# A change to a kernel

A Trainium2 kernel in raw Bass. Each change is traced through the code before it is run; then its result is given, and at the end why.

## The inputs

From the reference program:

~~~python
D_MODEL = 1024
BATCH = 1
SEQ = 512
DEPTH = 1
CHUNK = 64
QBLK = 128
ATT_HEADS = 16
ATT_HEAD_DIM = 64
ATT_WIDTH = ATT_HEADS * ATT_HEAD_DIM
POOL_WINDOWS = (2, 4, 8, 16)
POOL_GROUPS = len(POOL_WINDOWS)
POOL_WIDTH = D_MODEL
POOL_GROUP_DIM = POOL_WIDTH // POOL_GROUPS
SSM_EXPAND = 2
SSM_INNER = SSM_EXPAND * D_MODEL
SSM_HEAD_DIM = 64
SSM_HEADS = SSM_INNER // SSM_HEAD_DIM
SSM_GROUPS = 4
SSM_HEADS_PER_GROUP = SSM_HEADS // SSM_GROUPS
SSM_STATE = 128
SSM_CONV = 4
SSM_CONV_DIM = SSM_INNER + 2 * SSM_GROUPS * SSM_STATE
N_BRANCHES = 3
N_EXPERTS = 16
N_EXPERT_GROUPS = 4
EXPERTS_PER_GROUP = N_EXPERTS // N_EXPERT_GROUPS
TOP_K = 2
EXPERT_DFF = 512
MOE_BLOCK = 256
DEEPNORM_ALPHA = (2 * DEPTH) ** 0.25
DEEPNORM_BETA = (8 * DEPTH) ** -0.25
LN_EPS = 1e-5
RMS_EPS = 1e-6
IN_SPLITS = (ATT_WIDTH, ATT_WIDTH, ATT_WIDTH, ATT_HEADS, POOL_WIDTH,
             SSM_INNER, SSM_CONV_DIM, SSM_HEADS, N_BRANCHES * D_MODEL)
IN_WIDTH = sum(IN_SPLITS)
DEPTH_2 = 2
def setup_inputs(seed=0):
    out = dict(first_inputs(seed))
    for name, value in second_inputs(seed + 1).items():
        if name != "x":
            out[name + "_2"] = value
    return out
def setup_inputs(seed=0):
    import zlib
    import numpy as np
    out = dict(_drawn_inputs(seed))
    spreads = {}
    factors = {'b_forget': 44.68,
     'pool_scale': 3.384,
     'conv_b': 8.0,
     'd_skip': 6.687,
     'ssm_norm_w': 3.836,
     'b_ada': 2.943,
     'ln_ffn_b': 2.697,
     'mla_q_norm_2': 8.0,
     'mla_kv_norm_2': 8.0,
     'ssm_log_dt_2': 61.976,
     'ssm_a_re_2': 64.0,
     'ssm_a_im_2': 55.736,
     'ssm_b_re_2': 64.0,
     'ssm_b_im_2': 64.0,
     'ssm_c_re_2': 64.0,
     'ssm_c_im_2': 64.0,
     'ssm_b_glu_2': 64.0,
     'mlp_b1_2': 8.0,
     'mlp_b2_2': 6.092,
     'mod_mix_b_2': 8.0,
     'mod_ffn_b_2': 5.072,
     'ln_mix_b_2': 3.735,
     'ln_ffn_b_2': 3.889}
    for name, (base, spread) in spreads.items():
        noise = np.random.default_rng([zlib.crc32(name.encode()), seed]).standard_normal(out[name].shape)
        drawn = base * np.exp(spread * noise) if base else spread * noise
        out[name] = __import__('jax').numpy.asarray(drawn.astype(out[name].dtype))
    for name, factor in factors.items():
        out[name] = (out[name] * factor).astype(out[name].dtype)
    return out
~~~

## The kernel

This version passes the check below. Parts that the changes do not touch are left out, as marked.

~~~python
from contextlib import ExitStack, contextmanager
import math
import concourse.bass as bass
from concourse import mybir
# ... lines 5 to 10 stand in the diff
P = 128
D = 1024
KD = D // P
T = 512
TB = T // P
STRIP = 512
FT = STRIP // P
HALF = STRIP // 2
HT = HALF // P
HEADS, HD = 16, 64
G_SSM, R_SSM, P_SSM, N_SSM = 4, 8, 64, 128
SSM_INNER = G_SSM * R_SSM * P_SSM
KG = SSM_INNER // G_SSM // P
KI = SSM_INNER // P
CONV = 4
XBC_TILES = (SSM_INNER + 2 * G_SSM * N_SSM) // P
Q0, K0, V0 = 0, D, 2 * D
F0 = 3 * D
U0 = F0 + HEADS
Z0 = U0 + D
XBC0 = Z0 + SSM_INNER
B0 = XBC0 + SSM_INNER
C0 = B0 + G_SSM * N_SSM
DT0 = XBC0 + XBC_TILES * P
GATE0 = DT0 + G_SSM * R_SSM
IN_WIDTH = GATE0 + 3 * D
POOL_WINDOWS = (2, 4, 8, 16)
PAD = max(POOL_WINDOWS)
NE, EG, DFF = 16, 4, 512
KE = DFF // P
TOP = 2
SPILL = (TOP * T - NE) // P
NBLK = NE + SPILL + 1
ALPHA_1 = 2 ** 0.25
LN_EPS, RMS_EPS = 1e-5, 1e-6
MLA_HEADS, NOPE, ROPE, VD = 8, 128, 64, 128
QL, KVL = 256, 128
GC, STATE = 16, 64
S5_GROUPS = D // GC
S5_TILES = S5_GROUPS * STATE // P
DF2 = 4 * D
K2 = DF2 // P
ALPHA_2 = 4 ** 0.25
NEG = -1e30
ALIGN = 512
TWO_PI = 2 * math.pi
PI_SAFE = 3.1415925
PI_A = 6.28125
PI_B = 0.0019350051879882812
PI_C = TWO_PI - PI_A - PI_B
ROUND = 12582912.0
S5_CHUNK = 8
S5_CHUNKS = T // S5_CHUNK
S5_HALF = S5_CHUNK // 2
VECTORS = [
    ("c", 8), ("b_ada", 48), ("pool_scale", 8), ("conv_b", 24), ("ssm_norm_w", 16), ("ln_mix_g", 8), ("ln_mix_b", 8),
    ("conv_w", 96), ("ln_ffn_g", 8), ("ln_ffn_b", 8), ("c_2", 8), ("mla_kv_norm_2", 1), ("mla_q_norm_2", 2),
    ("mod_mix_b_2", 48), ("mod_ffn_b_2", 48), ("ssm_a_re_2", 32),
    ("mlp_b1_2", 64), ("mlp_b2_2", 16), ("ssm_a_im_2", 32), ("ssm_d_2", 8), ("ssm_b_glu_2", 8),
    ("ln_mix_g_2", 16), ("ln_mix_b_2", 16), ("ln_ffn_g_2", 16), ("ln_ffn_b_2", 16),
]
def vector_places():
    at, places = 0, {}
    for name, rows in VECTORS:
        if at % P + rows > P:
            at += P - at % P
        places[name] = (at, rows)
# ... lines 78 to 107 left out
    def sb(self, name, shape, dt=F32, stack=None):
        row = 4 * math.prod(shape[1:])
        return (stack or self.stack).enter_context(self.nc.sbuf_tensor(name, shape, dt, align_bytes=ALIGN if row >= ALIGN else 32))
# ... lines 111 to 150 left out
def opening_stage(k, plain, xt, xn, qkv):
# ... lines 152 to 157 left out
    with k.stage("opening", "rows_zeroed", "first_rows", "rows_loaded", *(f"x_loaded{b}" for b in range(TB)), "pool_step", "consts_ready",
                 "first_turned", "params_turned", "params_copied", "block_turned", "x_copied", "summed", "mean_ready", "squared", "log_done",
                 "root_done", "scaled", "n_turned", "n_copied", "exp_done", "silu_step", "silu_done", *(f"strip{n}" for n in range(2 * STRIPS)),
# ... lines 161 to 191 left out
        def _(sp):
# ... lines 193 to 201 left out
            load_rows(sp, later_rows, s["rows_loaded"])
# ... lines 203 to 220 left out
        def _(pe):
# ... lines 222 to 226 left out
            def turn_tile(c):
# ... lines 228 to 231 left out
                for b in range(TB):
                    pe.wait_ge(s["scaled"], b + 1)
# ... lines 234 to 268 left out
            for kk in range(KD):
                if kk == KD - 2:
                    pe.wait_ge(s["rows_loaded"], 16 * len(later_rows))
# ... lines 272 to 283 left out
        def _(act):
# ... lines 285 to 302 left out
            for b in range(TB):
                act.wait_ge(s["mean_ready"], b + 1)
# ... lines 305 to 308 left out
            act.activation(rstd[:], var[:], ACT.Ln, scale=1.0 / D, bias=k.eps_ln[:]).then_inc(s["log_done"], 1)
            act.wait_ge(s["log_done"], 1)
            act.activation(rstd[:], rstd[:], ACT.Exp, scale=-0.5).then_inc(s["root_done"], 1)
# ... lines 312 to 339 left out
        def _(dve):
# ... lines 341 to 367 left out
            for b in range(TB):
                dve.wait_ge(s[f"x_loaded{b}"], 16)
                step(dve.tensor_reduce(total[:, b:b + 1], xt[:, b, :], AX.X, ALU.add))
                dve.tensor_scalar(mean[:, b:b + 1], total[:, b:b + 1], -1.0 / D, None, ALU.mult).then_inc(s["mean_ready"], 1)
# ... lines 372 to 375 left out
            dve.wait_ge(s["mean_ready"], TB)
            dve.wait_ge(s["root_done"], 1)
            for b in range(TB):
                dve.wait_ge(s["block_turned"], b + 1)
                dve.tensor_scalar(xt[:, b, :], xt[:, b, :], mean[:, b:b + 1], rstd[:, b:b + 1], ALU.add, ALU.mult).then_inc(s["scaled"], 1)
# ... lines 381 to 455 left out
class SplitProducts:
    SEMS = ("raw_loaded0", "raw_loaded1", "raw_loaded2", "raw_loaded3", "high_done", "low_done", "half_used", "x_high", "x_low")
    PRIMED = ("low_done", "half_used")
    def __init__(self, k, s, sb, parts=None):
# ... lines 460 to 464 left out
    def load(self, sp, n, src, base=0):
# ... lines 466 to 496 left out
    def __init__(self, k, block, s, sb, w, x=None, then=None, x_parts=None, ahead=None, parts=None):
# ... lines 498 to 570 left out
            turn(n)
            if n >= 1:
                weigh(n - 1)
        weigh(n_units - 1)
    def vector(dve, i):
        base = n_units * i
        step = Steps(dve, s["soft_step"], 2 * base)
        def row_max(n):
            b = units[n][1]
            dve.wait_ge(s["scores_done"], 1 + base + n + 1)
            diagonal = ps[:, n % 3, b * P:(b + 1) * P]
            step(dve.tensor_tensor(diagonal, diagonal, k.future_mask[:], ALU.add))
            if n == 0:
                dve.wait_ge(s["exp_done"], 1 + base)
            dve.tensor_reduce(nmax[:, n:n + 1], ps[:, n % 3, 0:(b + 1) * P], AX.X, ALU.max, negate=True).then_inc(s["max_done"], 1)
        def normalise(n):
            b = units[n][1]
            dve.wait_ge(s["exp_done"], 1 + base + n + 1)
            step(dve.reciprocal(rinv[:, n:n + 1], rsum[:, n:n + 1]))
            row = p_tiles[:, n % 3, 0:(b + 1) * P]
            dve.tensor_scalar(row, row, rinv[:, n:n + 1], None, ALU.mult).then_inc(s["probs_done"], 1)
        row_max(0)
        for n in range(n_units):
            if n + 1 < n_units:
                row_max(n + 1)
            normalise(n)
        return step.n
    def scalar(act, i):
        base = n_units * i
        def exponent(n):
            b = units[n][1]
            act.wait_ge(s["max_done"], base + n + 1)
            if n >= 3:
                act.wait_ge(s["turned"], base + n - 2)
            act.activation(p_tiles[:, n % 3, 0:(b + 1) * P], ps[:, n % 3, 0:(b + 1) * P], ACT.Exp, bias=nmax[:, n:n + 1],
                           accum_out=rsum[:, n:n + 1]).then_inc(s["exp_done"], 1)
        def copy_turned(n):
            b = units[n][1]
            act.wait_ge(s["turned"], base + n + 1)
            if n >= 2:
                act.wait_ge(s["weighed"], 1 + base + n - 1)
            act.activation(pt_tiles[:, n % 2, 0:(b + 1) * P], ps[:, 3 + n % 2, 0:(b + 1) * P], ACT.Copy).then_inc(s["turned_copied"], 1)
        exponent(0)
        for n in range(n_units):
            if n + 1 < n_units:
                exponent(n + 1)
            copy_turned(n)
    return tensor, vector, scalar
SOFTMAX = ("scores_done", "exp_done", "probs_done", "turned", "turned_copied", "weighed", "max_done", "soft_step", "o_copied")
def attention_stage(k, o, scratch, parts, halves, spare):
    ps, w_in = k.ps, k.ins["w_in"][0]
    pairs, duals = HEADS // 2, TB
    UNITS = 2 * duals
    MOD_SLOTS, MOD_HALVES = 3, 6
    MOD_STRIPS, MOD_KD = MOD_HALVES // 2, KD // 2
    MOD_TILES = MOD_STRIPS * FT
    GROUP = 32
    mod_matrices = (k.ins["mod_mix_w_2"], k.ins["mod_ffn_w_2"])
    with k.stage("attention", "bias_loaded", "forget_step", "forget_act", "w_high", "w_low", "proj_done", "proj_copied", "v_turned", "v_copied",
                 "f_summed", "f_stored", "dt_copied", "dt_stored", "f_loaded0", "f_loaded1", "mask_ready", "scores_done", "max_done", "exp_done", "inv_done", "probs_done", "turned", "turned_copied",
                 "weighed", "o_copied", "mod_loaded0", "mod_loaded1", "mod_loaded2", "mod_step", "mod_used", "mod_summed",
                 "mod_rows_copied", "mod_turned", "mod_copied", "late_loaded0", "late_loaded1", "late_loaded2", "late_used", "silu_wide", primed=("w_high", "w_low") * 3 + ("proj_done",)) as (block, s, sb):
        raw, mod_w = k.qkv_raw, k.mod_w
        bias = sb("bias", [HEADS, 1])
        f_v, f_e, f_ln, ones, f_sum = (scratch[0:HEADS, j, :] for j in (0, 1, 2, 3, 7))
        qt, kt = sb("qt", [P, 2, T]), sb("kt", [P, 2, T])
        v = sb("v", [P, 2, TB, P])
# ... lines 638 to 644 stand in the diff
        silu_wide = sb("silu_wide", [P, KD, GROUP])
        late = [m.rearrange("p (k n) -> p k n", k=MOD_KD) for m in (spare, k.w[:, 0, KD // 2 * STRIP:], k.w[:, 1, 0:KD // 2 * STRIP])]
        final = pairs - 1
        @block.sync
        def _(sp):
            k.clear(sp)
            def load_mod(m):
                i, j = m // MOD_HALVES, m % MOD_HALVES
                st, half = (j, 0) if i == final else (j // 2, j % 2)
                if m >= MOD_SLOTS:
                    sp.wait_ge(s["mod_used"], m - MOD_SLOTS + 1)
                sp.dma_start(mod_w[m % MOD_SLOTS], half_strip(i, st, half)).then_inc(s[f"mod_loaded{m % MOD_SLOTS}"], 16)
            def half_strip(i, st, half):
                layer, strip_no = i // (pairs // 2), i % (pairs // 2) * MOD_STRIPS + st
                rows = slice(half * MOD_KD * P, (half + 1) * MOD_KD * P)
                w = mod_matrices[strip_no // (3 * D // STRIP)][layer][rows, :]
                return columns(w, strip_no % (3 * D // STRIP) * STRIP)
            def load_forget(i):
                src = k.forget_store[2 * i:2 * i + 2, :].rearrange("(o h) t -> o h t", o=1).to_broadcast([P, 2, T])
                sp.dma_start(f_rows[:, i % 2], src).then_inc(s[f"f_loaded{i % 2}"], 16)
            sp.dma_start(bias[:], k.ins["b_forget"].rearrange("l h -> h l")).then_inc(s["bias_loaded"], 16)
            for j in range(MOD_SLOTS):
                load_mod(j)
            for dst, name in ((k.dt_bias, "dt_bias"), (k.a_log, "a_log")):
                sp.dma_start(dst[:], k.ins[name].rearrange("l h -> h l"), allow_slow_non_contiguous=True).then_inc(k.small_loaded, 16)
            sp.wait_ge(s["dt_copied"], 1)
            sp.dma_start(k.dt_raw, dt).then_inc(s["dt_stored"], 16)
            sp.wait_ge(s["f_summed"], 1)
            sp.dma_start(k.forget_store, f_sum).then_inc(s["f_stored"], 16)
            sp.wait_ge(s["f_stored"], 16)
            load_forget(0)
            load_forget(1)
            for i in range(pairs):
                for j in range(MOD_HALVES):
                    if i >= 1 and i + 1 < pairs and j == MOD_SLOTS:
                        sp.wait_ge(s["max_done"], UNITS * i)
                        load_forget(i + 1)
                    if j == (MOD_SLOTS if i == 0 else 0) and i + 2 < pairs:
                        sp.wait_ge(s["w_low"], 3 * (i + 1))
                        load_qkv(k, sp, i + 2)
                    if i == final - 1 and j == 0:
                        sp.wait_ge(s["w_low"], 3 * pairs)
                        halves.load(sp, 0)
                    if i == final - 1 and j >= MOD_SLOTS:
                        st = j - MOD_SLOTS
                        sp.dma_start(late[st], half_strip(final, st, 1)).then_inc(s[f"late_loaded{st}"], 16)
                    if MOD_SLOTS <= MOD_HALVES * i + j < MOD_HALVES * final + MOD_SLOTS:
                        load_mod(MOD_HALVES * i + j)
            sp.wait_ge(s["late_used"], 1)
            halves.load(sp, 1)
            halves.load(sp, 2)
            sp.wait_ge(s["mod_summed"], pairs)
            halves.load(sp, 3)
            sp.wait_ge(s["dt_stored"], 16)
        @block.tensor
        def _(pe):
            def project(i, j, first, last):
                bank = (4, 5, 7)[j] if i == 0 else 7
                if first == 0:
                    pe.wait_ge(s["w_low"], 3 * i + j + 1)
                    if i > 0 and j == 0:
                        pe.wait_ge(s["v_copied"], i)
                    elif i > 0:
                        pe.wait_ge(s["proj_copied"], 3 * i + j)
                for kk in range(first, last):
                    for n, (w, x) in enumerate(((0, 0), (0, 1), (1, 0))):
                        mm = pe.matmul(ps[:, bank, :], parts[:, j, w, kk, :], k.hp[:, x, kk, :], start=(kk == 0 and n == 0),
                                       stop=(kk == KD - 1 and n == 2))
# ... lines 713 to 719 left out
            def scores(i, b):
# ... lines 721 to 728 left out
                for hh in range(2):
                    unit = UNITS * i + 2 * b + hh
                    pe.matmul(ps[:, unit % 4, b * P:n], eye[:], mask[:], start=False, stop=True).then_inc(s["scores_done"], 1)
# ... lines 732 to 815 left out
        def _(act):
# ... lines 817 to 859 left out
            act.activation(eye[:], k.ident[:], ACT.Copy).then_inc(s["mask_ready"], 1)
            act.activation(mask[:], k.future_mask[:], ACT.Copy, scale=-1.0).then_inc(s["mask_ready"], 1)
# ... lines 862 to 1843 left out
def residual_stage(k, name, halves, x, x_parts, alpha, gate, mod_rows, first, router):
    ps = k.ps
    base, N = halves.first[name], D // HALF
    norm_sems = [f"norm_{x}" for x in TokenNorm.SEMS]
    with k.stage(name, "x_high", "x_low", "x_scaled", "seventh_done", "evicted", "rows_stored", "router_loaded", "wide_ready", *norm_sems) as (block, s, sb):
# ... lines 1849 to 1876 left out
        def _(act):
            k.sums.copy(act, (0, 2))
            def scaled(first, last):
# ... lines 1880 to 1885 left out
            scaled(0, 4)
            halves.high(act, base + 2)
            scaled(4, KD)
# ... lines 1889 to 1892 left out
            act.wait_ge(norm.s["var_ready"], 1)
            act.activation(norm.rstd, norm.rstd, ACT.Ln, bias=k.eps_ln[:]).then_inc(norm.s["log_done"], 1)
            act.wait_ge(norm.s["log_done"], 1)
            act.activation(rstd, norm.rstd, ACT.Exp, scale=-0.5).then_inc(norm.s["root_done"], 1)
# ... lines 1897 to 1936 left out
class Router:
# ... lines 1938 to 1946 left out
    def widen(self, pool, shift, loaded, done):
# ... lines 1948 to 1951 left out
        for first, col in ((0, shift + KD), (SHIFT, shift)):
# ... lines 1953 to 1984 left out
    def load(self, sp, n, h, e=None):
# ... lines 1986 to 2024 left out
def routing_stage(k, m, mod_rows, router):
# ... lines 2026 to 2030 left out
    with k.stage("routing", "consts_ready", "centred", "x_copied", "x_kept", "n_ready", "rows_ready", "rows_loaded", "wide_loaded", "scaled", "x_ready", "y_turned",
                 "y_scaled", "squared", "logits_done", "bias_ready", "var_ready", "log_done", "root_done", "turn_ready", "pair_ready", "pair_turned",
# ... lines 2033 to 2064 left out
        def _(sp):
# ... lines 2066 to 2068 left out
            sp.dma_start(row_pair, mod_rows[0:2, :]).then_inc(s["rows_loaded"], 16)
# ... lines 2070 to 2104 left out
        def _(pe):
# ... lines 2106 to 2137 left out
            pe.wait_ge(s["rows_loaded"], 16)
# ... lines 2139 to 2166 left out
        def _(act):
# ... lines 2168 to 2173 left out
            def affine(c):
                act.wait_ge(s["scaled"], c + 1)
# ... lines 2176 to 2192 left out
            act.wait_ge(s["var_ready"], 1)
            act.activation(var[:], var[:], ACT.Ln, bias=k.eps_ln[:]).then_inc(s["log_done"], 1)
            act.wait_ge(s["log_done"], 1)
            act.activation(root[:], var[:], ACT.Exp, scale=-0.5).then_inc(s["root_done"], 1)
            act.wait_ge(s["root_done"], 1)
# ... lines 2198 to 2224 left out
        def _(dve):
# ... lines 2226 to 2231 left out
            def scaled(c):
                dve.tensor_tensor(k.x[:, c, :], k.x[:, c, :], rstd, ALU.mult).then_inc(s["scaled"], 1)
# ... lines 2234 to 2238 left out
            def centred(c):
                dve.scalar_tensor_tensor(out=k.x[:, c, :], in0=ps[:, 1, :], scalar=-1.0 / D, in1=k.x[:, c, :], op0=ALU.mult,
                                         op1=ALU.add).then_inc(s["centred"], 1)
            scaled(0)
            centred(4)
            centred(5)
            scaled(1)
            centred(6)
            centred(7)
            for c in range(2, KD):
                if c >= 4:
                    dve.wait_ge(s["centred"], c - 3)
                scaled(c)
# ... lines 2252 to 2263 left out
            dve.scalar_tensor_tensor(out=var[:], in0=var[:], scalar=1.0 / D, in1=square[:], op0=ALU.mult, op1=ALU.subtract).then_inc(s["var_ready"], 1)
# ... lines 2265 to 2268 left out
            dve.wait_ge(s["root_done"], 1)
# ... lines 2270 to 2576 left out
def combine_stage(k, m, mod_rows, latent):
    ps = k.ps
    with k.stage("combine", "first_scaled", "added", "vec_step", "mean_ready", "squared", "log_done", "root_done", "normed", "turned",
# ... lines 2580 to 2596 left out
        def _(dve):
            step = Steps(dve, s["vec_step"])
            def normed(b):
                dve.wait_ge(s["root_done"], b + 1)
# ... lines 2601 to 2624 left out
        def _(act):
# ... lines 2626 to 2632 left out
            for b in range(TB):
# ... lines 2634 to 2636 left out
                act.activation(sq, rows[0][:, b, :], ACT.Copy, scale=-1.0 / D, accum_out=mean[:, b:b + 1]).then_inc(s["mean_ready"], 1)
                act.wait_ge(s["mean_ready"], b + 1)
                act.activation(sq, rows[0][:, b, :], ACT.Square, bias=mean[:, b:b + 1], accum_out=var[:, b:b + 1]).then_inc(s["squared"], 1)
                act.wait_ge(s["squared"], b + 1)
                act.activation(root[:, b:b + 1], var[:, b:b + 1], ACT.Ln, scale=1.0 / D, bias=k.eps_ln[:]).then_inc(s["log_done"], 1)
                act.wait_ge(s["log_done"], b + 1)
                act.activation(root[:, b:b + 1], root[:, b:b + 1], ACT.Exp, scale=-0.5).then_inc(s["root_done"], 1)
# ... lines 2644 to 2664 left out
def latent_stage(k, loads, cq, ckv, k_pe, cos, sin):
    ps = k.ps
    half = ROPE // 2
    with k.stage("latent", "freq_ready", "pos_loaded", "h_ready", "pos_ready", "angle_done", "vec_step", "sin_done", "proj_done", "sq_done", "ms_done", "log_done",
                 "root_done") as (block, s, sb):
# ... lines 2670 to 2711 left out
        def _(act):
# ... lines 2713 to 2721 left out
            def invert(j):
                act.wait_ge(s["ms_done"], j + 1)
                act.activation(root[:, j, :], ps[:, 5 + j, :], ACT.Ln, scale=1.0 / NORMS[j][0], bias=k.eps_rms[:]).then_inc(s["log_done"], 1)
                act.wait_ge(s["log_done"], j + 1)
                act.activation(root[:, j, :], root[:, j, :], ACT.Exp, scale=-0.5).then_inc(s["root_done"], 1)
# ... lines 2727 to 2731 left out
        def _(dve):
# ... lines 2733 to 2746 left out
            for j, (_, first, n, norm) in enumerate(NORMS):
                dve.wait_ge(s["root_done"], j + 1)
# ... lines 2749 to 2993 left out
class TokenNorm:
    SEMS = ("sum_ready", "shift_done", "shifted", "d_added", "squared", "q_added", "mean_done", "var_done", "spread", "var_ready", "log_done",
            "root_done", "centred", "normed")
    FIRST = 2 * P
    def __init__(self, k, s, name, bank, sq, d_sum, q_sum):
        self.k, self.x, self.sq, self.d_sum, self.q_sum = k, k.x, sq, d_sum, q_sum
        self.shift, self.mean, self.var = (k.ps[:, bank + j, :] for j in range(3))
        self.s = {x: s[f"{name}_{x}"] for x in self.SEMS}
        self.rstd = d_sum
    def pe_shift(self, pe):
        s = self.s
        pe.wait_ge(s["sum_ready"], 1)
        pe.matmul(self.shift, self.k.ones[:], self.d_sum, start=True, stop=True).then_inc(s["shift_done"], 1)
    def pe_sums(self, pe):
# ... lines 3008 to 3012 left out
        for c in (KD - 2, KD - 1):
            pe.wait_ge(s["shifted"], c + 1)
            mm = pe.matmul(self.mean, ones, self.x[:, c, :], start=False, stop=(c == KD - 1))
            if c == KD - 1:
                mm.then_inc(s["mean_done"], 1)
# ... lines 3018 to 3020 left out
    def act_square(self, act, c):
        s = self.s
        act.wait_ge(s["shifted"], c + 1)
# ... lines 3024 to 3026 left out
    def act_spread(self, act):
        s = self.s
        act.wait_ge(s["mean_done"], 1)
        act.activation(self.q_sum, self.mean, ACT.Square, scale=1.0 / D).then_inc(s["spread"], 1)
    def act_root(self, act):
        s = self.s
        act.wait_ge(s["var_ready"], 1)
        act.activation(self.rstd, self.rstd, ACT.Ln, bias=self.k.eps_ln[:]).then_inc(s["log_done"], 1)
        act.wait_ge(s["log_done"], 1)
        act.activation(self.rstd, self.rstd, ACT.Exp, scale=-0.5).then_inc(s["root_done"], 1)
    def dve_sum(self, dve):
        dve.tensor_tensor(self.d_sum, self.x[:, 0, :], self.x[:, 1, :], ALU.add).then_inc(self.s["sum_ready"], 1)
    def dve_shift(self, dve, c):
# ... lines 3040 to 3042 left out
        dve.scalar_tensor_tensor(out=x, in0=self.shift, scalar=-1.0 / self.FIRST, in1=x, op0=ALU.mult, op1=ALU.add).then_inc(s["shifted"], 1)
    def dve_add(self, dve, c):
        s = self.s
        dve.wait_ge(s["shifted"], c + 1)
        if c >= 2:
            dve.wait_ge(s["d_added"], c - 1)
        before = self.x[:, 0, :] if c == 1 else self.d_sum
# ... lines 3050 to 3055 left out
        before = self.sq[:, 0, :] if c == 1 else self.q_sum
# ... lines 3057 to 3070 left out
    def dve_centre(self, dve, c):
# ... lines 3072 to 3074 left out
        dve.scalar_tensor_tensor(out=x, in0=self.mean, scalar=-1.0 / D, in1=x, op0=ALU.mult, op1=ALU.add).then_inc(s["centred"], 1)
    def dve_var(self, dve):
        s = self.s
        dve.wait_ge(s["var_done"], 1)
        dve.scalar_tensor_tensor(out=self.rstd, in0=self.var, scalar=1.0 / D, in1=self.q_sum, op0=ALU.mult,
                                 op1=ALU.subtract).then_inc(s["var_ready"], 1)
    def dve_scale(self, dve, c):
        s, x = self.s, self.x[:, c, :]
        if c == 0:
            dve.wait_ge(s["root_done"], 1)
        dve.wait_ge(s["centred"], c + 1)
        dve.tensor_tensor(x, x, self.rstd, ALU.mult).then_inc(s["normed"], 1)
class WeightSums:
# ... lines 3088 to 3099 left out
    def form(self, pool, products):
        two, three, right, four = (self.total(n) for n in range(4))
        pool.wait_ge(self.copied, 64)
        for n, (dst, src, behind) in enumerate(((two, self.block(0, 1), 12), (right, self.block(1, 1), 22), (three, right, 54), (four, three, 62))):
            pool.wait_ge(products, behind)
            pool.dma_start(dst, src, accum_op=ALU.add).then_inc(self.formed, 16)
# ... lines 3106 to 3115 left out
def tail_stage(k, layer, w_mix, x_parts, big, divided, ahead, beside, later):
# ... lines 3117 to 3126 left out
    norm_sems = [f"{a}_{x}" for a in ("mix", "ffn") for x in TokenNorm.SEMS]
    with k.stage(name, "high_done", "low_done", "tile_done", "cols_step", "x_scaled", "evicted", "h_done", "x_high", "x_low", "x_ready",
                 "relu_done", "squared", "hidden_high", "hidden_low", "added", "next_high", "next_low",
                 *norm_sems, *S5Parameters.SEMS) as (block, s, sb):
# ... lines 3131 to 3183 left out
        def _(pool):
# ... lines 3185 to 3188 left out
            scale, shift, gate = (k.mod[:, ffn + j * KD:ffn + (j + 1) * KD] for j in (1, 0, 2))
            step(pool.tensor_tensor(vec[:, H_SCALE], g1, scale, ALU.mult))
            step(pool.tensor_tensor(vec[:, H_SHIFT], sh1, scale, ALU.mult))
            step(pool.tensor_tensor(vec[:, H_SHIFT], vec[:, H_SHIFT], shift, ALU.add))
# ... lines 3193 to 3196 left out
            scale, shift = (k.mod[:, mix + 24 + j * KD:mix + 24 + (j + 1) * KD] for j in (1, 0))
            step(pool.tensor_tensor(vec[:, N_SCALE], g2, scale, ALU.mult))
            step(pool.tensor_tensor(vec[:, N_SHIFT], sh2, scale, ALU.mult))
            step(pool.tensor_tensor(vec[:, N_SHIFT], vec[:, N_SHIFT], shift, ALU.add))
# ... lines 3201 to 3385 left out
                norm.dve_centre(dve, 1)
                norm.dve_var(dve)
                norm.dve_centre(dve, 2)
                norm.dve_centre(dve, 3)
                for c in range(KD):
                    norm.dve_scale(dve, c)
                    if c + 4 < KD:
                        norm.dve_centre(dve, c + 4)
                    if c >= 1:
                        x_low(c - 1, parts_before)
                x_low(KD - 1, parts_before)
            low(0)
            low(1)
            for n in range(RES):
                if n + 2 <= RES:
                    low(n + 2)
                if n == RES - 1:
                    low(EXTRA)
                for c in range(2 * n, 2 * n + 2):
                    evict(c)
                    if c >= KD - 2:
                        mix_norm.dve_shift(dve, c)
                if n < RES - 1:
                    mix_norm.dve_pair(dve, n)
            normalise(mix_norm, 0)
            low(EXTRA + 1)
            for n in range(RES, N):
                i, m = of(n)
                if m < UP:
                    square(n)
                if EXTRA + 1 < n + 2 < N:
                    low(n + 2)
                if m < UP:
                    hidden_low(n)
                elif (m - UP) % 2 == 1:
                    if n == N - 1:
                        for j in range(2):
                            dve.wait_ge(s["next_high"], j + 1)
                            ahead.low(dve, j, s["next_low"])
                    add(n)
                    g = (m - UP) // 2
                    if i == STEPS - 1 and g < GROUPS - 1:
                        ffn_norm.dve_pair(dve, g)
                beside.beside(n)
            normalise(ffn_norm, KD)
            for j in range(2, 4):
                dve.wait_ge(s["next_high"], j + 1)
                ahead.low(dve, j, s["next_low"])
def closing_stage(k, layer, w_mix, x_parts, big, divided, sums, out):
    ps, w1 = k.ps, k.ins["mlp_w1_2"][layer]
    mix, ffn = 48 + 24 * layer, 96 + 24 * layer
    RES, STEPS, UP, DOWN = KD // HT, 4, 4, 7
    N = RES + STEPS * (UP + DOWN)
    SECOND_UP = RES + 1
    AHEAD = 3
    HTOK = T // 2
    PAIRS = STEPS * UP
    TURNS = ((1, 1), (1, 2), (1, 3), (2, 1))
    norm_sems = [f"mix_{x}" for x in TokenNorm.SEMS]
    FIRST, BEFORE, SECOND, BEHIND, LEFT, ALL, ACROSS, SIDE = range(8)
    STATIONARY = {PRODUCT_11: BEFORE, PRODUCT_THREE: ALL, PRODUCT_TWO: LEFT, PRODUCT_21: BEHIND, PRODUCT_22: ACROSS, PRODUCT_RIGHT: SIDE,
                  PRODUCT_FOUR: SECOND}
    BANK = {PRODUCT_11: 4, PRODUCT_THREE: 6, PRODUCT_RIGHT: 4, PRODUCT_FOUR: 2, PRODUCT_TWO: 6, PRODUCT_22: 4, PRODUCT_21: 0}
    KEPT = (PRODUCT_FOUR, PRODUCT_21)
    READ = [p for p in range(DOWN) if p not in KEPT]
    PER_STEP = 2 * len(READ)
    def reads(i, q, j):
        return PER_STEP * i + 2 * READ.index(q) + j + 1
    with k.stage("closing", "high_done", "low_done", "tile_done", "cols_step", "x_scaled", "evicted", "h_done", "x_high", "x_low", "x_ready",
                 "relu_done", "squared", "comb_step", "combined", "hidden_high", "hidden_low", "z_step", "x_turned", "x_copied", "gate_stored",
                 "gate_loaded", "rows_loaded", "joined", "scaled", "x_late0", "x_early0", "x_early1", "x_late1", "centred", "rooted", "shifted0", "shifted1", "mean_done", "var_ready", "mean_ready", "log_done", "root_done", "last_step", "row_ready", "stored", *norm_sems) as (block, s, sb):
        parts = divided
        h_parts = k.hp2
        r, e = sb("r", [P, 2, T]), sb("e", [P, 8, HTOK])
        q = e[:, 0:4].rearrange("p (c h) t -> p c (h t)", c=2)
        sums_room = sb("sums", [P, 2, T])
        z_late = sb("z_late", [P, 2, 2, STRIP])
        stats, agg = sb("stats", [P, TB, 2, 6]), sb("agg", [P, TB, 2])
        root, nmean, var = sb("root", [P, TB]), sb("nmean", [P, 2]), sb("var", [P, 2])
        vec = k.vec
        mix_norm = TokenNorm(k, s, "mix", 0, r, sums_room[:, 0, :], sums_room[:, 1, :])
        loads = [k.raw_base[slot] for slot in range(4)]
        b1 = k.places["mlp_b1_2"][0] + layer * K2
        gate_mix, gate_ffn = mix + 2 * KD, ffn + 2 * KD
        wide = k.h.rearrange("p c t -> p (c t)")
        gate, gain, shift = (wide[:, j * D:(j + 1) * D] for j in range(3))
        def z(t, half):
            return z_late[:, t - 2, half] if t >= 2 else k.big_plain[:, t, 14 + half, :]
        def z_row(t):
            return z_late[:, t - 2].rearrange("p h n -> p (h n)") if t >= 2 else k.big_plain[:, t, 14:16, :].rearrange("p h n -> p (h n)")
        def total(q, j):
            if q == PRODUCT_THREE:
                return sums_room[:, j, :]
            return z(*{PRODUCT_11: (2 + j, 0), PRODUCT_22: (2 + j, 1), PRODUCT_RIGHT: (j, 0), PRODUCT_TWO: (j, 1)}[q])
        def x_tile(t, half):
            return k.x[:, 4 * half:4 * half + 4, t * P:(t + 1) * P]
        def up(n):
            t = n - RES
            if t < UP + 1:
                return t // UP, t % UP
            block_no, v = divmod(t - UP - 1, DOWN + UP)
            if block_no == STEPS - 1 or v < DOWN or (block_no == STEPS - 2 and v >= DOWN + UP - 1):
                return None
            return (block_no + 1, v - DOWN + 1) if v < DOWN + UP - 1 else (block_no + 2, 0)
        def down(n):
            u = n - RES - UP - 1
            if u >= N - RES - UP - 1 - DOWN:
                return STEPS - 1, u - (N - RES - UP - 1 - DOWN)
            return divmod(u, DOWN + UP)
        def source(n):
            if n < RES:
                return columns(w_mix, n * HALF, HALF)
            if up(n):
                i, m = up(n)
                return columns(w1, i * D + m * HALF, HALF)
            return sums.source(*down(n))
        def raw(n):
            if n < RES or up(n):
                return raw_half(k, n)
            return raw_half(k, n).rearrange("p k n -> p (k n)").rearrange("p (k n) -> p k n", n=STRIP)
        def w_part(n, j):
            return low_half_of(k, n) if j else parts[:, n % 4 // 2, n % 2]
        def strip_part(n, j):
            return w_part(n, j).rearrange("p k n -> p (k n)").rearrange("p (k n) -> p k n", n=STRIP)
        def bank(n, f):
            if n < RES:
                return 2 * n + f
            i, m = up(n)
            return ((4 + 2 * m) % 8 if i == 0 else 6) + f
        def hidden(which, v):
            at = 2 * (which - 1)
            return big[:, v, at:at + 2, :].rearrange("p c (h t) -> p (c h) t", t=HTOK)
        def hidden_slice(m, v):
            return big[:, v, m // 2:14:2, m % 2 * HTOK:(m % 2 + 1) * HTOK]
        def tiles_to(n):
            return HT * (n + 1)
        @block.sync
        def _(sp):
            k.clear(sp)
            sp.dma_start(k.gate_row.rearrange("o (c p) -> p (o c)", p=P), k.mod[:, gate_ffn:gate_ffn + KD], allow_slow_non_contiguous=True).then_inc(s["gate_stored"], 16)
            for n in range(4, N):
                sp.wait_ge(s["tile_done"], tiles_to(n - 4))
                sp.dma_start(raw(n), source(n)).then_inc(k.raw_loaded[n % 4], 16)
                if n == N - DOWN + 3:
                    sp.wait_ge(s["gate_stored"], 16)
                    sp.dma_start(gate, k.gate_row.to_broadcast([P, D])).then_inc(s["gate_loaded"], 16)
# ... lines 3532 to 3543 stand in the diff
            step = Steps(pool, s["cols_step"])
            g1, sh1 = (k.cols[:, k.places[x][0] + layer * KD:k.places[x][0] + (layer + 1) * KD] for x in ("ln_mix_g_2", "ln_mix_b_2"))
            b2 = k.cols[:, k.places["mlp_b2_2"][0] + layer * KD:k.places["mlp_b2_2"][0] + (layer + 1) * KD]
            scale, shift_f, gate_f = (k.mod[:, ffn + j * KD:ffn + (j + 1) * KD] for j in (1, 0, 2))
            step(pool.tensor_tensor(vec[:, H_SCALE], g1, scale, ALU.mult))
            step(pool.tensor_tensor(vec[:, H_SHIFT], sh1, scale, ALU.mult))
            step(pool.tensor_tensor(vec[:, H_SHIFT], vec[:, H_SHIFT], shift_f, ALU.add))
            step(pool.tensor_scalar(vec[:, X_SCALE], g1, ALPHA_2, None, ALU.mult))
            step(pool.tensor_tensor(vec[:, ROOM], b2, gate_f, ALU.mult))
            step(pool.tensor_scalar(vec[:, X_SHIFT], sh1, ALPHA_2, None, ALU.mult))
            step(pool.tensor_tensor(vec[:, X_SHIFT], vec[:, X_SHIFT], vec[:, ROOM], ALU.add))
            pool.wait_ge(s["x_copied"], 2 * TB)
            for n, (first, half, done) in enumerate(((2, 0, "x_late0"), (0, 0, "x_early0"), (0, 1, "x_early1"), (2, 1, "x_late1"))):
# ... lines 3557 to 3565 stand in the diff
                pool.wait_ge(s[f"shifted{t}"], 16)
        @block.tensor
        def _(pe):
            def three(n, f, kk, x):
                for j, (w, v) in enumerate(((0, 0), (0, 1), (1, 0))):
                    mm = pe.matmul(ps[:, bank(n, f), :], w_part(n, w)[:, kk, f * P:(f + 1) * P], x[:, v, kk, :],
                                   start=(kk == 0 and j == 0), stop=(kk == KD - 1 and j == 2))
                return mm
            def products(n, x):
                for f in range(HT):
                    if n > SECOND_UP:
                        i, m = up(n)
                        if UP * i + m >= UP:
                            pe.wait_ge(s["relu_done"], HT * (UP * i + m - 1) + f + 1)
                        if i > 0 and m == 1:
                            pe.wait_ge(s["z_step"], reads(i - 1, PRODUCT_TWO, f))
                    for kk in range(KD):
                        mm = three(n, f, kk, x)
                    mm.then_inc(s["tile_done"], 1)
            def down_three(n, i, q, j, kt):
                for a, (v, w) in enumerate(((0, 0), (1, 0), (0, 1))):
                    mm = pe.matmul(ps[:, BANK[q] + j, :], hidden(STATIONARY[q], v)[:, kt, j * P:(j + 1) * P], strip_part(n, w)[:, kt, :],
                                   start=(kt == 0 and a == 0 and (q not in KEPT or i == 0)),
                                   stop=(kt == 3 and a == 2 and (q not in KEPT or i == STEPS - 1)))
                return mm
            def room(i, q, j):
                if q == PRODUCT_11:
                    if i > 0:
                        pe.wait_ge(s["z_step"], reads(i - 1, PRODUCT_22, j))
                    if i == 1:
                        pe.wait_ge(s["x_copied"], 2 * TB - 2)
                    if i == 2:
                        pe.wait_ge(s["x_copied"], 2 * TB)
                elif q == PRODUCT_THREE:
                    pe.wait_ge(s["relu_done"], HT * min(UP * (i + 1) + 1, PAIRS))
                elif q not in KEPT:
                    pe.wait_ge(s["z_step"], reads(i, {PRODUCT_RIGHT: PRODUCT_11, PRODUCT_TWO: PRODUCT_THREE, PRODUCT_22: PRODUCT_RIGHT}[q], j))
            def down_products(n):
                i, q = down(n)
                pe.wait_ge(s["relu_done"], HT * UP)
                for j in range(2):
                    room(i, q, j)
                    for kt in range(4):
                        pe.wait_ge(s["hidden_low"], UP * i + kt + 1)
                        mm = down_three(n, i, q, j, kt)
                    mm.then_inc(s["tile_done"], 1)
            def first_two(n):
                i, q = down(n)
                for v in range(2):
                    pe.wait_ge(s["low_done"], n + v + 1)
                    for j in range(2):
                        room(i, q + v, j)
                        for kt in range(3):
                            pe.wait_ge(s["hidden_low"], UP * i + kt + 1)
                            down_three(n + v, i, q + v, j, kt)
                pe.wait_ge(s["hidden_low"], UP * i + 4)
                for v in range(2):
                    for j in range(2):
                        down_three(n + v, i, q + v, j, 3).then_inc(s["tile_done"], 1)
            def turn(g):
                t, half = g // 2, g % 2
                if g >= 2:
                    pe.wait_ge(s["x_copied"], g - 1)
                for c in range(4):
                    mm = pe.transpose(ps[:, 4 + g % 2, c * P:(c + 1) * P], k.x[:, 4 * half + c, t * P:(t + 1) * P], k.ident[:])
                mm.then_inc(s["x_turned"], 1)
            for n in range(RES):
# ... lines 3633 to 3661 left out
        def _(act):
# ... lines 3663 to 3739 left out
            def root_of(t, variance, scale):
                if t < 2:
                    act.wait_ge(s["var_ready"], t + 1)
                else:
                    act.wait_ge(s["mean_ready"], t - 1)
                act.activation(root[:, t:t + 1], variance, ACT.Ln, scale=scale, bias=k.eps_ln[:]).then_inc(s["log_done"], 1)
                act.wait_ge(s["log_done"], t + 1)
                act.activation(root[:, t:t + 1], root[:, t:t + 1], ACT.Exp, scale=-0.5).then_inc(s["root_done"], 1)
            act.wait_ge(s["x_early0"], 32)
            act.wait_ge(s["x_early1"], 32)
            room = e[:, 0:4].rearrange("p v t -> p (v t)")
            for t in range(2):
                act.activation(room, z_row(t), ACT.Copy, scale=-1.0 / D, accum_out=nmean[:, t:t + 1]).then_inc(s["mean_done"], 1)
                act.wait_ge(s["mean_done"], t + 1)
                act.activation(room, z_row(t), ACT.Square, bias=nmean[:, t:t + 1], accum_out=var[:, t:t + 1]).then_inc(s["var_ready"], 1)
# ... lines 3755 to 3757 left out
            for t in range(2):
                act.wait_ge(s["centred"], t + 1)
                act.activation(z_row(t), z_row(t), ACT.Copy, scale=root[:, t:t + 1]).then_inc(s["rooted"], 1)
        @block.vector
        def _(dve):
# ... lines 3763 to 3765 left out
            joined, scale_step = (Steps(dve, s[x]) for x in ("joined", "scaled"))
            end = Steps(dve, s["last_step"])
# ... lines 3768 to 3803 left out
            def join(dst, src, op):
                joined(dve.tensor_tensor(both(dst), both(dst), both(src), op))
            def gate_of(half):
                return gate[:, half * STRIP:(half + 1) * STRIP]
            def scaled(q):
# ... lines 3809 to 3813 left out
            def mean(t):
                end.after(end.n)
                dve.bn_aggr(agg[:, t, :], stats[:, t].rearrange("p h n -> p (h n)")).then_inc(s["mean_ready"], 1)
            def take(q, n):
                dve.wait_ge(s["tile_done"], tiles_to(n))
                at = BANK[down(n)[1]]
                joined(dve.tensor_tensor(both(q), both(q), ps[:, at:at + 2, :], ALU.add))
            def last_step(n):
                i, p = down(n)
                if p in READ[:3]:
# ... lines 3824 to 3829 left out
                    else:
                        join(PRODUCT_RIGHT, PRODUCT_THREE, ALU.add)
                        join(PRODUCT_TWO, PRODUCT_RIGHT, ALU.subtract)
                        dve.wait_ge(s["gate_loaded"], 16)
                        scaled(PRODUCT_11)
                elif p == PRODUCT_FOUR:
                    take(PRODUCT_RIGHT, n)
                    scaled(PRODUCT_RIGHT)
                elif p == PRODUCT_TWO:
                    take(PRODUCT_TWO, n)
                    scaled(PRODUCT_TWO)
                    take(PRODUCT_22, n)
                elif p == PRODUCT_22:
                    take(PRODUCT_22, n)
                    scaled(PRODUCT_22)
                    dve.wait_ge(s["x_late0"], 32)
                    dve.wait_ge(s["rows_loaded"], 32)
                else:
# ... lines 3848 to 3852 left out
                    dve.wait_ge(s["x_late1"], 32)
# ... lines 3854 to 3857 left out
                    for t in range(2):
                        dve.wait_ge(s["var_ready"], t + 1)
                        dve.scalar_tensor_tensor(out=z_row(t), in0=z_row(t), scalar=nmean[:, t:t + 1], in1=gain, op0=ALU.add, op1=ALU.mult).then_inc(s["centred"], 1)
                    for t in range(2, TB):
                        last_norm(t)
            def last_norm(t):
                dve.wait_ge(s["mean_ready"], t - 1)
                end(dve.scalar_tensor_tensor(out=z_row(t), in0=z_row(t), scalar=agg[:, t, 0:1], in1=gain, op0=ALU.subtract, op1=ALU.mult))
                dve.wait_ge(s["root_done"], t + 1)
                dve.scalar_tensor_tensor(out=z_row(t), in0=z_row(t), scalar=root[:, t:t + 1], in1=shift, op0=ALU.mult, op1=ALU.add).then_inc(s["row_ready"], 1)
# ... lines 3868 to 3890 left out
            for n in range(RES, N):
# ... lines 3892 to 3901 left out
                else:
                    i, p = down(n)
                    if i == STEPS - 1:
                        last_step(n)
# ... lines 3906 to 3922 left out
class S5Parameters:
    SEMS = ("dt_loaded", "b_loaded", "exp_done", "vec_step", "part_ready", "part_stored")
# ... lines 3925 to 3928 left out
    def __init__(self, k, sb):
        J, C = S5_TILES, S5_CHUNK
# ... lines 3931 to 4078 left out
class S5Responses:
    SEMS = ("d_loaded", "zeroed", "vec_step", "c_turned", "c_copied", "x_out", "v_loaded")
    PART = S5_PART
    def __init__(self, k, par, room, sb):
        J = S5_TILES
# ... lines 4084 to 4127 left out
    def vector(self, dve, tab):
# ... lines 4129 to 4131 left out
        eye = k.ident[S5_LAST, P - GC:P].rearrange("p (g j c) -> p g j c", g=1, j=1).to_broadcast([P - 96, 2, J, GC])
        step(dve.tensor_tensor(self.d_row[S5_LAST], self.d_row[S5_LAST], eye, ALU.mult))
# ... lines 4134 to 4160 left out
def s5_stage(k, tab, par, resp, u, g, g_parts, parts, raw):
    ps = k.ps
    J, C, JQ = S5_TILES, S5_CHUNK, S5_PART
# ... lines 4164 to 4610 left out
        sb = lambda n, shape: k.sb(n, shape, stack=branch)
# ... lines 4612 to 4701 left out
~~~

## The check

Each version is built for the chip and then run in the instruction-level simulator with its race detector on. The run must end, and the outputs must be finite and agree with the reference within bounds. A version can fail by a data race, a semaphore race, a deadlock, NaN or inf, wrong values, a read of memory that it has not written, or a refusal by the build. The simulator fills memory that was never written with NaN and refuses most reads of bytes that still belong to an earlier tile. The race detector takes semaphore waits and drains, with what follows from them, as order. Queue order serves between TensorE's matmuls and transposes, except in the row-tile case below; on another engine it does not order a compute instruction's write after an earlier compute instruction's read, whatever the distance. It also counts as data races, when nothing orders them, two engines on one PSUM bank and 32-partition quadrant, reads included; two matmuls from different row tiles of one tiling mode into one bank and quadrant; and two Pool instructions in which different Q7 cores both read or both write the same 16 partitions, the cores being counted from each operand's start partition. A wait on an engine's compute instruction covers its earlier compute instructions. Most reads of SBUF or PSUM bytes last written under another tensor's name are refused, padding included.

## Change 1, to the kernel above

~~~diff
--- before.py
+++ after.py
@@ -5,6 +5,7 @@
 F32 = mybir.dt.float32
 I32 = mybir.dt.int32
 F32R = mybir.dt.float32r
+BF16 = mybir.dt.bfloat16
 ALU = mybir.AluOpType
 ACT = mybir.ActivationFunctionType
 AX = mybir.AxisListType
@@ -638,7 +639,7 @@
         p_tiles, pt_tiles, vt = scratch[:, 0:4, :], scratch[:, 4:6, :], scratch[:, 6, :]
         f_rows = sb("f_rows", [P, 2, 2, T])
         dt = scratch[DT_ROW:GATED, 7, :]
-        eye, mask = sb("eye", [P, P], F32R), sb("mask", [P, P], F32R)
+        eye, mask = sb("eye", [P, P], BF16), sb("mask", [P, P], BF16)
         nmax, rsum, rinv = sb("nmax", [P, UNITS]), sb("rsum", [P, UNITS]), sb("rinv", [P, UNITS])
         mod_sum = sb("mod_sum", [P, 2, MOD_STRIPS, STRIP])
         mod_rows = sb("mod_rows", [MOD_STRIPS * GROUP, 2, HALF])
@@ -3532,12 +3533,14 @@
                 if n == N - DOWN + 4:
                     for dst, src in ((gain, k.ins["ln_ffn_g_2"][layer:layer + 1]), (shift, k.ins["ln_ffn_b_2"][layer:layer + 1])):
                         sp.dma_start(dst, src.to_broadcast([P, D])).then_inc(s["rows_loaded"], 16)
+            sp.wait_ge(s["rows_loaded"], 32)
+            for j in range(2):
+                sp.dma_start(out[0, j * P:(j + 1) * P, :], shift).then_inc(s["stored"], 16)
             for j in range(2):
                 sp.wait_ge(s["row_ready"], j + 1)
                 sp.dma_start(out[0, (2 + j) * P:(3 + j) * P, :], z_row(2 + j)).then_inc(s["stored"], 16)
-            for j in range(2):
-                sp.wait_ge(s[f"shifted{j}"], 16)
-                sp.dma_start(out[0, j * P:(j + 1) * P, :], z_row(j)).then_inc(s["stored"], 16)
+            sp.wait_ge(s["shifted0"], 16)
+            sp.wait_ge(s["shifted1"], 16)
             sp.wait_ge(s["stored"], 16 * TB)
         @block.gpsimd
         def _(pool):
@@ -3557,9 +3560,10 @@
                 pool.wait_ge(s["scaled"], 2 * n + 2)
                 for t in (first, first + 1):
                     pool.dma_start(z(t, half).rearrange("p (c n) -> p c n", n=P), x_tile(t, half), accum_op=ALU.add).then_inc(s[done], 16)
+            pool.wait_ge(s["stored"], 32)
             for t in range(2):
                 pool.wait_ge(s["rooted"], t + 1)
-                pool.dma_start(z_row(t), shift, accum_op=ALU.add).then_inc(s[f"shifted{t}"], 16)
+                pool.dma_start(out[0, t * P:(t + 1) * P, :], z_row(t), accum_op=ALU.add).then_inc(s[f"shifted{t}"], 16)
             for done in ("x_late0", "x_early0", "x_early1", "x_late1"):
                 pool.wait_ge(s[done], 32)
             for t in range(2):
~~~

### Trace

1. The hunks in order.
   - `BF16` is added as a name.
   - `eye` and `mask` in the attention stage go from F32R to BF16, shape [128, 128]. ACT writes them and the mask matmuls on PSUM banks 0 to 3 read them.
   - Closing, SP: a wait on `rows_loaded` at 32, then two stores of `shift` to out rows 0..255, each adding 16 to `stored`. The stores of rows 2 and 3 stay. The stores of `z_row(0)` and `z_row(1)` go, and both `shifted` waits remain.
   - Closing, Pool: a new wait on `stored` at 32. The accumulate now reads `z_row(t)` and adds into out in DRAM, where before it added `shift` into SBUF.

2. Is the BF16 pair legal? `act.activation(eye[:], k.ident[:], ACT.Copy)` writes SBUF with a narrower dtype, which the PSUM write rule does not concern. `pe.matmul(ps[:, unit % 4, b * P:n], eye[:], mask[:], start=False, stop=True)` has both operands bf16 and an fp32 PSUM output. `start=False` adds onto bits set by the earlier score matmuls, whose exact lines are left out. Both operands start at partition 0 on 128 rows, the full array. The names and `mask_ready` counts stay.

3. Does BF16 change values? Identity entries 0 and 1 are exact. The mask is a scaled copy of `k.future_mask`. Its fill is left out, but `NEG = -1e30` is the printed constant; bf16 has fp32's exponent range, so 1e30 stays finite and huge. A rounding of a value that only forces an exponential to 0 has no effect. Products are 0 or that one finite value. Space falls by 256 bytes a tensor at most.

4. Are gain and shift loaded before the new stores? At n = N-DOWN+4, SP issues two loads with `.then_inc(s["rows_loaded"], 16)`, 32 in total. The wait at 32 takes the full total, so both have landed. Afterwards `shift` is only read: by DVE in `last_norm` and by these two stores. No printed line rewrites it, so that read is covered.

5. Who increments `stored`, and in what order?
   - S0: `out[0, 0:128] <- shift`, 0 to 16.
   - S1: `out[0, 128:256] <- shift`, +16.
   - R2: after `row_ready` 1, store of `z_row(2)`, +16.
   - R3: after `row_ready` 2, store of `z_row(3)`, +16.
   
   The total is 64, and SP's last wait at `16 * TB` = 64 takes all four. Pool's new wait is at 32, an intermediate value. It means S0 and S1 only if R2 and R3 cannot contribute before it.

6. Is R2 held until S0 and S1 have landed? SP has no wait on `stored` between the loops. Its next gate is `sp.wait_ge(s["row_ready"], 1)`, raised by DVE in `last_norm(2)`. That needs `mean_ready` 1 and `root_done` 3, which come from DVE and ACT and do not read `stored`. Issue order on SP does not close it: the Trainium skill's DMA page says completion is not FIFO per issuing engine, and that DMAs in flight sharing one semaphore can fill each other's counts. So by amount S0 plus R2 make 32 without S1, and partial counts from three DMAs can make it while S1 is unfinished.

7. Is R2 instead held behind Pool's wait? Pool's printed work after the wait is the two accumulates, which raise `shifted0` and `shifted1`. SP reads these only after R2 and R3 are issued. DVE waits for `x_late1` at 32, but that comes from Pool DMAs before the new wait. No printed line carries Pool's passing of 32 to `row_ready`. The increments of R2 and R3 are therefore unordered with that wait, whatever the timing.

8. What follows for memory? The accumulate for t = 1 reads and writes out rows 128..255, which S1 writes. With 32 made of partial counts from the three DMAs, nothing orders S1 before it, and a plain write landing inside the accumulate's read-modify-write would be lost. This is the same fault seen from the data side. In a usual schedule the shift stores start well before `row_ready`, so numbers would likely be right.

9. Remaining closing checks. An accumulating DMA from Pool is SWDGE, as required; both sides are fp32 and [128, 1024]. `z_row(t)` is complete: `rooted` t+1 comes after ACT's scaling, and each DVE write is covered by `centred`. SP and Pool both wait on `shifted0` and `shifted1` at 16, so out is finished at the end. No cycle: the wait that the change puts before S0 and S1 is only for loads, and SP's earlier waits do not depend on Pool's new wait, so Pool's 32 is always reached. Adding shift last to the scaled row gives the same sum as before.

10. Weighing: the attention change closes and the closing arithmetic is right. The fault is the wait at 32 on a semaphore with four DMA increments of 16, two of them unordered with the wait. That holds on every schedule for a detector that follows order, while the overlap on out is only possible. A semaphore race on `stored` is the expected first report.

Verdict before the run: it fails with a semaphore race (chance of passing: 10 in 100).

### Result

The version failed with a semaphore race.

~~~text
SemaphoreRace: SP (I-21000) increments semaphore 214:closing_stored from 32 to 48 and is not ordered after Pool (I-21036)'s wait for it >= 32, which can be met by SP (I-20997) (incremented it to 16), SP (I-20998) (incremented it to 32) and also by SP (I-20998) (incremented it to 32) and this update: on hardware the wait may pass after either.
~~~

## Trying a fix

Steps 6 and 7 found this fault: I-20997 and I-20998 are the two shift stores, I-21000 is the store of z_row(2), and I-21036 is Pool's new wait on closing_stored at 32. The repair must place I-21000 behind both shift stores' increments.

~~~diff
--- before.py
+++ after.py
@@ -3537,4 +3537,5 @@
             for j in range(2):
                 sp.dma_start(out[0, j * P:(j + 1) * P, :], shift).then_inc(s["stored"], 16)
+            sp.wait_ge(s["stored"], 32)
             for j in range(2):
                 sp.wait_ge(s["row_ready"], j + 1)
~~~

SP now issues neither row store until both shift stores have completed, so every increment past 32 is ordered after the two that Pool's wait counts. The total stays 64. The new wait adds a dependence only on the two stores, so it closes no cycle. The remaining risk is a fault the report hid: the accumulate into DRAM or the bf16 mask giving wrong values. Both looked sound in the trace. Chance of passing: 90 in 100.

The patched version passed the check.

The run confirms that the added SP wait on `stored` at 32 clears the report and that no second fault shows in the check; nothing was run on a chip. It cures the fault and gives up the overlap of the `z_row(2)` and `z_row(3)` stores with the two `shift` stores. The cause's "must place I-21000 behind both" is too strong: a semaphore of their own for the `shift` stores would also remove the shared count.

## Why change 1 failed

The deciding rule is in the message and in the Trainium skill's DMA page: DMAs in flight on one semaphore can fill each other's counts. A later increment is safe if it follows the wait, or follows the increments that the wait counted; the patch supplies the second. Before the change, SP alone waited on `stored`, at its full total, and each accumulate had its own `shifted` semaphore.

A chip is exposed too. With partial counts Pool's accumulate into rows 0 to 127 could run beside the first `shift` store, and in step 8's case the one into rows 128 to 255 beside the second. The DMA page says that a write landing inside an accumulate's read and write of the same bytes is lost.

The trace in hindsight. The forecast was right, and steps 5 to 7 decided it. The message pairs the late increment with the second `shift` store where step 6 took the first; either pair can make 32. Step 2 left the score matmuls unseen and step 3 the fill of `k.future_mask`, resting there on `NEG`. The patched version keeps the BF16 `eye` and `mask`, the accumulate into `out` and the order of adding `shift`, so its pass settles those doubts of steps 2, 3 and 9 for the simulator. The overlap on `out` named in step 8 is closed, since Pool's wait can now be met only by both `shift` stores.

To carry over. When a change adds a wait partway up a semaphore that several DMAs increment, list every increment and check that the later ones are ordered after that wait or after the increments it counts; issue order on SP does neither.
